# A change to a kernel

A Trainium2 kernel in Tile for eight cores. Each change is traced through the code before it is run; then its result is given, and at the end why.

## The inputs

From the reference program:

~~~python
D_MODEL = 1024
BATCH = 1
SEQ = 1024
DEPTH = 1
CHUNK = 64
DN_HEADS = 4
DN_DK = 128
DN_DV = 128
DN_CONV = 4
SG_GROUPS = 4
SG_GROUP_DIM = 128
SG_BLOCK = 128
FFN_DIM = 2816
FFN_CONV = 3
LN_EPS = 1e-5
RMS_EPS = 1e-6
L2_EPS = 1e-6
DEEPNORM_ALPHA = (2 * DEPTH) ** 0.25
DEEPNORM_BETA = (8 * DEPTH) ** -0.25
QK_W = DN_HEADS * DN_DK
V_W = DN_HEADS * DN_DV
SG_W = SG_GROUPS * SG_GROUP_DIM
IN_SPLIT_SIZES = (2 * QK_W + V_W, V_W, DN_HEADS, DN_HEADS, 2 * SG_W, 2 * D_MODEL)
IN_COLS = sum(IN_SPLIT_SIZES)
kernel_name = "hybrid_deltanet_spatialgate_convffn_deepnorm"
_first_inputs = setup_float32
_narrow_inputs = setup_float32
~~~

The reference program's inputs, by name, type and shape, before any split over the cores:

~~~text
x: bfloat16 [1, 1024, 1024]
w_in: bfloat16 [1, 1024, 5128]
conv_qkv: bfloat16 [1, 4, 1536]
a_log: bfloat16 [1, 4]
dt_bias: bfloat16 [1, 4]
dn_norm_w: bfloat16 [1, 128]
w_branch_a: bfloat16 [1, 512, 1024]
sg_ln_g: bfloat16 [1, 512]
sg_ln_b: bfloat16 [1, 512]
w_spatial: bfloat16 [1, 4, 128, 128]
b_spatial: bfloat16 [1, 4, 128]
w_branch_b: bfloat16 [1, 512, 1024]
w_out: bfloat16 [1, 1024, 1024]
ln1_g: bfloat16 [1, 1024]
ln1_b: bfloat16 [1, 1024]
w_up: bfloat16 [1, 1024, 5632]
conv_ffn: bfloat16 [1, 3, 5632]
w_down: bfloat16 [1, 2816, 1024]
ln2_g: bfloat16 [1, 1024]
ln2_b: bfloat16 [1, 1024]
~~~

## The kernel

This version passes the check below. Parts that the changes do not touch are left out, as marked.

~~~python
import numpy as np
import ml_dtypes
import concourse.bass as bass
from concourse import mybir
from concourse.libnrt import PhysicalAddress, logical_to_physical_core_id, get_dma_mask_from_physical
BF = mybir.dt.bfloat16
F32 = mybir.dt.float32
ACT = mybir.ActivationFunctionType
OP = mybir.AluOpType
POOL = mybir.EngineType.Pool
SP = mybir.EngineType.SP
ALPHA = 2.0 ** 0.25
FT = 11
def input_shard_spec():
    return {
        "a_log": (None, "hbm"),
        "dt_bias": (None, "hbm"),
        "sg_ln_g": (None, "hbm"),
        "sg_ln_b": (None, "hbm"),
        "w_spatial": (None, "hbm", None, None),
        "b_spatial": (None, "hbm", None),
        "w_branch_a": (None, None, "hbm"),
# ... lines 23 to 26 left out
def route(arm, r):
    phys = logical_to_physical_core_id(arm.logical - arm.logical % 8 + r)
    return PhysicalAddress.from_phys(phys), get_dma_mask_from_physical(int(arm) % 128, phys)
def lanes(arm, src, dst):
    base = arm.logical - arm.logical % 8
    a = logical_to_physical_core_id(base + src)
    b = logical_to_physical_core_id(base + dst)
    return bin(get_dma_mask_from_physical(a, b)).count("1")
def const_tables():
    i = np.arange(128)
    J, I = np.meshgrid(i, i, indexing="ij")
# ... lines 38 to 47 left out
def kernel(tc, ins, outs):
# ... lines 49 to 68 left out
    with ExitStack() as es:
        cst = es.enter_context(tc.sbuf_pool(name="cst", bufs=1))
        def T(shape, dt, name):
            return cst.tile(shape, dt, name=name)
# ... lines 73 to 80 left out
        st_r = T([128, 4], F32, "st_r")
# ... lines 82 to 88 left out
        onesB = T([128, 128], BF, "onesB")
# ... lines 90 to 96 left out
        c1 = ph1.enter_context(tc.sbuf_pool(name="c1", bufs=1))
        wk = ph1.enter_context(tc.sbuf_pool(name="w1", bufs=2))
        pmm = ph1.enter_context(tc.psum_pool(name="pmm", bufs=2))
        pdn = ph1.enter_context(tc.psum_pool(name="pdn", bufs=4))
        ptr = ph1.enter_context(tc.psum_pool(name="ptr", bufs=2))
        def T1(shape, dt, name):
            return c1.tile(shape, dt, name=name)
        queue = []
        pend = []
        late = []
        slots = []
        def free():
            return len(slots) < 2 or slots[-2][0]
        def fill(n):
            for _ in range(n):
                if not queue or (queue[0][0] and not free()):
                    return
                queue.pop(0)[1]()
        def burn(n):
            while queue and n > 0:
                queue.pop(0)[1]()
                n -= 1
        def flush():
            while pend:
                pend.pop(0)()
        def settle():
            flush()
            while late:
                late.pop(0)()
        def MM(state=None):
            if state is None:
                settle()
                state = [True]
            elif not free():
                settle()
            slots.append(state)
            return pmm.tile([128, 512], F32, name="mm")
        def DN():
            return pdn.tile([128, 512], F32, name="dn")
        def TR():
            return ptr.tile([128, 1024], BF, name="tr")
        def blk(t, it):
            return t[:, it, :]
        def pb(t, it):
            return t[:, it * 128:(it + 1) * 128]
        def chs(t, it):
            c, h = it // 2, it % 2
            return t[:, h, c * 128:(c + 1) * 128]
        def flat(t):
            return t[:].rearrange("p a b -> p (a b)")
        dve.memset(onesB[:], 1.0)
# ... lines 148 to 159 left out
        act.dma_start(out=cw_raw[:], in_=ins["conv_qkv"][0].rearrange("j (s c) -> j s c", s=3)[:, :, bass.ds(ap256, 256)])
        def wload(off, n, at, splits=1):
            t = at.rearrange("p (a n) -> p a n", a=8)
            src = w_in[:, bass.ds(off, n)].rearrange("(a p) c -> p a c", p=128)
            for i in range(splits):
                a0, a1 = 8 * i // splits, 8 * (i + 1) // splits
                sp.dma_start(out=t[:, a0:a1, :], in_=src[:, a0:a1, :])
            return t
        w_k = wload(sp.snap(512 + p256), 256, arena2[:, 0:2048], 2)
        w_v = wload(sp.snap(1024 + p256), 256, arena2[:, 4096:6144])
        w_q = wload(p256, 256, arena2[:, 2048:4096])
        w_vs = wload(sp.snap(2568 + p256), 256, arena2[:, 8192:10240])
        w_u = wload(sp.snap(2056 + p256), 256, arena2[:, 10240:12288])
        w_z = wload(sp.snap(1536 + p256), 256, arena2[:, 6144:8192])
# ... lines 174 to 183 left out
        w_gb = wload(sp.snap(4104 + p512), 512, arena[:, 4096:8192], 2)
        w_ga = wload(sp.snap(3080 + p512), 512, arena[:, 0:4096], 2)
# ... lines 186 to 195 left out
        def late_loads():
            for i in range(2):
                sp.dma_start(out=wo[:, 2 * i:2 * i + 2, :], in_=ins["w_out"][0].rearrange("(a p) c -> p a c", p=128)[:, 2 * i:2 * i + 2, :])
            for i, nm in enumerate(("ln1_g", "ln1_b")):
                sp.dma_start(out=gb_raw[8 * i:8 * i + 8, :], in_=ins[nm][0].rearrange("(a c) -> a c", c=128))
            for i in range(2):
                sp.dma_start(out=cf_raw[33 * i:33 * i + 33, :], in_=ins["conv_ffn"][0][:, bass.ds(sp.snap(2816 * i + p1408), 1408)].rearrange("j (a c) -> j a c", c=128))
        CH = ((0, 3), (3, 6), (6, 9), (9, 11))
        wup = [t.rearrange("p (a s c) -> p a s c", a=8, s=2) for t in (wup0[:, 0:6144], wup0[:, 6144:12288], arena2[:, 0:6144], arena2[:, 6144:10240])]
        wu_src = ins["w_up"][0].rearrange("(a p) (s c) -> p a s c", p=128, s=2)
        def after(load, ins):
            tc.add_manual_dep(load.ins, ins.ins.name, mybir.DependencyInfo(mybir.DependencyClass.Sync, mybir.DependencyReason.DATA), reason="pace the loads")
        def load_up(j, dep=None):
            a0, a1 = CH[j]
            off = sp.snap(p1408 + 128 * a0)
            for q in range(0, 8, 2):
                for i in range(2):
                    ld = sp.dma_start(out=wup[j][:, q:q + 2, i, :], in_=wu_src[:, q:q + 2, i, bass.ds(off, (a1 - a0) * 128)])
                    if dep is not None:
                        after(ld, dep)
                        dep = None
# ... lines 217 to 228 left out
        sems = list(cc.sems)
        def xchg(dst, src, sem):
            for arm in tc.SwitchCoreId([POOL], n=128):
                pa, mask = route(arm, arm.logical % 8 ^ 1)
                cc.remote_dma(dst, src, remote_sem=sem, pid=pa.pnc, routing_id=pa.rid, dma_engine_mask=mask)
                n = bin(mask).count("1")
            cc.wait_inc(sem, n, acquire=[dst])
        hpF = T1([128, 4], F32, "hpF")
        ea = T1([128, 2], F32, "ea")
        junk1 = T1([128, 1], F32, "junk1")
# ... lines 239 to 244 left out
        xT = T1([128, 8, 259], BF, "xT")
# ... lines 246 to 256 left out
        dve.tensor_scalar(out=xh[:], in0=x_halo[:], scalar1=hmask[:, 0:1], scalar2=None, op0=OP.mult)
        tr = TR()
        pe.transpose(tr[:, 0:24], xh[:], ident[0:24, 0:24])
        dve.tensor_copy(xT[:, :, 0:3], tr[:, 0:24].rearrange("p (t a) -> p a t", a=8))
        done = set()
        def need(key):
            while key not in done:
                settle()
                burn(1)
        def group(mms, evac, key=None):
            box, state = [], [False]
            def end():
                state[0] = True
                done.add(key)
            def out():
                rest = evac(box[0])
                if callable(rest):
                    late.append(lambda: (rest(), end()))
                else:
                    end()
            def run(f, last):
                if not box:
                    box.append(MM(state))
                f(box[0])
                if last:
                    pend.append(out)
            for i, f in enumerate(mms):
                queue.append((i == 0, lambda f=f, last=i == len(mms) - 1: run(f, last)))
        def mm_cm(w, n, lo=3, width=256):
            return [lambda ps, kt=kt: pe.matmul(ps[:, 0:width], lhsT=w[:, kt, n * 128:(n + 1) * 128], rhs=xT[:, kt, lo:lo + width], start=kt == 0, stop=kt == 7) for kt in range(8)]
        def mm_tm(w, c):
            return [lambda ps, kt=kt: pe.matmul(ps[:, 0:256], lhsT=xT[:, kt, 3 + c * 128:131 + c * 128], rhs=w[:, kt, :], start=kt == 0, stop=kt == 7) for kt in range(8)]
        cw = T1([128, 3, 2, 4], BF, "cw")
        dgw = T1([128, 3, 8, 128], BF, "dgw")
        kT = T1([128, 2, 256], BF, "kT")
        qT = T1([128, 2, 256], BF, "qT")
        vT = T1([128, 2, 256], BF, "vT")
        raws = {(sg, h): T1([128, 259], BF, f"raw{sg}{h}") for sg in range(3) for h in range(2)}
        def diag(seg, eng):
            eng.tensor_tensor(out=dgw[:, seg, :, :], in0=ident.unsqueeze(1).to_broadcast([128, 8, 128]), in1=cw[:, seg, :, :].rearrange("p h j -> p (h j)").unsqueeze(2).to_broadcast([128, 8, 128]), op=OP.mult)
        def proj_group(seg, w, h):
            group(mm_cm(w, h, 0, 259), lambda ps: act.copy(raws[seg, h][:], ps[:, 0:259]))
        def conv_mms(seg, h):
            return [lambda ps, j=j: pe.matmul(ps[:, 0:256], lhsT=dgw[:, seg, h * 4 + j, :], rhs=raws[seg, h][:, j:j + 256], start=j == 0, stop=j == 3) for j in range(4)]
        def silu2(ps, dst, h):
            th = wk.tile([128, 256], BF, name="th")
            act.activation(out=th[:], in_=ps[:, 0:256], func=ACT.Tanh, scale=0.5)
            return lambda: dve.scalar_tensor_tensor(out=dst[:, h, :], in0=th[:], scalar=1.0, in1=ps[:, 0:256], op0=OP.add, op1=OP.mult)
        def conv_group(seg, dst, key):
            for h in range(2):
                group(conv_mms(seg, h), lambda ps, h=h: silu2(ps, dst, h), key + str(h))
        proj_group(1, w_k, 0)
        fill(8)
        psb = DN()
        for c in range(2):
            for kt in range(8):
                pe.matmul(psb[:, c * 4:c * 4 + 4], lhsT=xT[:, kt, 3 + c * 128:131 + c * 128], rhs=w_ba[:, kt, :, :].rearrange("p a b -> p (a b)"), start=kt == 0, stop=kt == 7)
        Y = T1([128, 2, 4], F32, "Y")
        psbv = psb[:, 0:8].rearrange("p (c f) -> p c f", c=2)
        dve.tensor_scalar(out=Y[:, :, 0:2], in0=psbv[:, :, 0:2], scalar1=-1.0, scalar2=None, op0=OP.mult)
        dve.tensor_tensor(out=Y[:, :, 2:4], in0=psbv[:, :, 2:4], in1=hpF[:, 0:2].unsqueeze(1).to_broadcast([128, 2, 2]), op=OP.add)
        spv = T1([128, 2, 4], F32, "spv")
        act.activation(out=spv[:], in_=Y[:], func=ACT.Softplus)
        act.activation(out=junk1[:], in_=onesB[:, 0:1], func=ACT.Exp)
        tr = TR()
# ... lines 322 to 332 left out
        dve.tensor_copy(g3[:, 0, :], gsf)
        dve.tensor_tensor(out=gr[:, 0, :], in0=gsf, in1=g3[:, 0, :], op=OP.subtract)
        dve.tensor_copy(g3[:, 1, :], gr[:, 0, :])
        dve.tensor_tensor(out=g3[:, 2, :], in0=gr[:, 0, :], in1=g3[:, 1, :], op=OP.subtract)
        sb = gsf[:, 4:8]
        flush()
        proj_group(1, w_k, 1)
        fill(8)
        flush()
        D = [T1([128, 4, 128], BF, f"D{n}") for n in range(2)]
        pg = DN()
        for m, lt in ((0, triB), (1, onesB[:])):
            for t in range(3):
                pe.matmul(pg[:, 4 * m:4 * m + 4], lhsT=lt, rhs=g3[:, t, 0:4], start=t == 0, stop=t == 2)
        G = T1([128, 8], F32, "G")
        dve.tensor_copy(G[:], pg[:, 0:8])
        def decay_mm(n):
            p = DN()
            for it in range(4):
                for t in range(3):
                    pe.matmul(pb(p, it), lhsT=g3[:, t, it:it + 1].to_broadcast([128, 128]), rhs=triB, start=t == 0, stop=False)
                for t in range(2 if n == 0 else 0):
                    pe.matmul(pb(p, it), lhsT=g3[:, t, 4 + it:5 + it].to_broadcast([128, 128]), rhs=ident, start=False, stop=False)
                pe.matmul(pb(p, it), lhsT=ident, rhs=(mS, mI)[n], start=False, stop=True)
            return p
        def decay_exp(n, p):
            for it in range(4):
                act.activation(out=blk(D[n], it), in_=pb(p, it), func=ACT.Exp, bias=G[:, it:it + 1], scale=-1.0)
        pd0 = decay_mm(0)
        psk = MM(), MM()
        for h in range(2):
            for f in conv_mms(1, h):
                f(psk[h])
        decay_exp(0, pd0)
        for h in range(2):
            silu2(psk[h], kT, h)()
        proj_group(2, w_v, 0)
        proj_group(2, w_v, 1)
        proj_group(0, w_q, 0)
        proj_group(0, w_q, 1)
        conv_group(2, vT, "v")
        conv_group(0, qT, "q")
        burn(10)
        sq = wk.tile([128, 2, 256], BF, name="sq")
        ss = DN()
        kk = DN()
        for h in range(2):
            dve.tensor_tensor(out=sq[:, h, :], in0=kT[:, h, :], in1=kT[:, h, :], op=OP.mult)
            for it in (h, 2 + h):
                pe.matmul(pb(kk, it), lhsT=chs(kT, it), rhs=chs(kT, it), start=True, stop=True)
            for it in (h, 2 + h):
                pe.matmul(ss[:, it:it + 1], lhsT=chs(sq, it), rhs=onesB[:, 0:1], start=True, stop=True)
        pd1 = decay_mm(1)
        burn(8)
        sse = T1([128, 8], F32, "sse")
        r2 = T1([128, 4], F32, "r2")
        dve.tensor_scalar(out=sse[:, 0:4], in0=ss[:, 0:4], scalar1=4e-6, scalar2=None, op0=OP.add)
        dve.reciprocal(out=r2[:], in_=sse[:, 0:4])
        r2s = T1([128, 4], F32, "r2s")
        dve.tensor_copy(r2s[:, 0:2], r2[:, 0:2])
        dve.tensor_scalar(out=r2s[:, 2:4], in0=r2[:, 2:4], scalar1=-1.0, scalar2=None, op0=OP.mult)
        LT = T1([128, 4, 128], BF, "LT")
# ... lines 395 to 397 left out
        def cs(t, c):
            return t[:, 2 * c:2 * c + 2, :]
        def cv(ap):
            return ap.rearrange("p (a b) -> p a b", a=2)
        trt = TR()
        for c in range(2):
            for it in (2 * c, 2 * c + 1):
                dve.scalar_tensor_tensor(out=blk(LT, it), in0=pb(kk, it), scalar=r2s[:, it:it + 1], in1=blk(D[0], it), op0=OP.mult, op1=OP.mult)
            dve.tensor_tensor(out=cs(LTs[0], c), in0=cs(LT, c), in1=lev[0].unsqueeze(1).to_broadcast([128, 2, 128]), op=OP.mult)
            V[c] = wk.tile([128, 2, 128], BF, name=f"V{c}")
            dve.tensor_tensor(out=V[c][:], in0=I2, in1=cs(LTs[0], c), op=(OP.subtract, OP.add)[c])
            for h in range(2):
                pe.transpose(pb(trt, 2 * c + h), blk(V[c], h), ident)
            Tm[c] = wk.tile([128, 2, 128], BF, name=f"Tm{c}")
            act.copy(flat(Tm[c]), trt[:, 256 * c:256 * c + 256])
        flush()
        decay_exp(1, pd1)
        burn(6)
        L4 = lambda i: lev[i].unsqueeze(1).to_broadcast([128, 4, 128])
        dve.tensor_tensor(out=LTs[1][:], in0=LT[:], in1=L4(1), op=OP.mult)
        dve.tensor_tensor(out=LTs[2][:], in0=LT[:], in1=L4(2), op=OP.mult)
        for i in range(3, 7):
            pool.tensor_tensor(out=LTs[i][:], in0=LT[:], in1=L4(i), op=OP.mult)
        e1 = T1([128, 4], F32, "e1")
        e2 = T1([128, 4], F32, "e2")
        eq = T1([128, 4], F32, "eq")
        gl = T1([128, 4], F32, "gl")
        bet = T1([128, 4], F32, "bet")
        R1 = T1([128, 4], F32, "R1")
        E2 = T1([128, 4], F32, "E2")
        rin = T1([128, 8], F32, "rin")
        vsc = T1([128, 4], F32, "vsc")
        kds = T1([128, 4], F32, "kds")
# ... lines 431 to 435 left out
        AqT = T1([128, 4, 128], BF, "AqT")
        eqd = T1([128, 4, 128], BF, "eqd")
        zg = T1([128, 2, 2, 128], BF, "zg")
        def small_exps():
            dve.tensor_tensor(out=R1[:], in0=G[:, 0:4], in1=sb, op=OP.add)
            dve.tensor_tensor(out=E2[:], in0=G[:, 0:4], in1=G[:, 4:8], op=OP.subtract)
            act.activation(out=e1[:], in_=R1[:], func=ACT.Exp, scale=-1.0)
            act.activation(out=e2[:], in_=E2[:], func=ACT.Exp)
            act.activation(out=eq[:], in_=G[:, 0:4], func=ACT.Exp, scale=-1.0)
            act.activation(out=gl[:], in_=G[:, 4:8], func=ACT.Exp, scale=-1.0)
            act.activation(out=bet[:], in_=sb, func=ACT.Exp, scale=-1.0)
        nwh = T1([128, 128], BF, "nwh")
        pool.tensor_scalar(out=nwh[:], in0=nw[:], scalar1=0.5, scalar2=None, op0=OP.mult)
        def z_evac(c):
            def f(ps):
                th = wk.tile([128, 256], BF, name="zt")
                act.activation(out=th[:], in_=ps[:, 0:256], func=ACT.Tanh, scale=0.5)
                def rest():
                    zs = wk.tile([128, 256], BF, name="zs")
                    dve.scalar_tensor_tensor(out=zs[:], in0=th[:], scalar=1.0, in1=ps[:, 0:256], op0=OP.add, op1=OP.mult)
                    for h in range(2):
                        pool.tensor_tensor(out=zg[:, c, h, :], in0=zs[:, h * 128:(h + 1) * 128], in1=nwh[:], op=OP.mult)
                return rest
            return f
        vs = T1([128, 2, 256], F32, "vs")
        bst = T1([128, 2, 6], F32, "bst")
        st = T1([128, 2, 2], F32, "st")
        uT = T1([128, 2, 256], BF, "uT")
        def vs_evac(c):
            def f(ps):
                act.activation(out=vs[:, c, :], in_=ps[:, 0:256], func=ACT.Gelu_apprx_tanh)
                def rest():
                    dve.bn_stats(out=bst[:, c, :], in_=vs[:, c, :])
                    dve.bn_aggr(out=st[:, c, :], in_=bst[:, c, :])
                    if c == 1:
                        xchg(st_r[:], st[:].rearrange("p c f -> p (c f)"), sems[1])
                return rest
            return f
        def u_evac(gI):
            def f(ps):
                act.activation(out=uT[:, gI, :], in_=ps[:, 0:256], func=ACT.Gelu_apprx_tanh)
            return f
        ta = T1([128, 4, 256], BF, "ta")
        tb = T1([128, 4, 256], BF, "tb")
        def gate_evac(dst, n):
            def f(ps):
                act.activation(out=dst[:, n, :], in_=ps[:, 0:256], func=ACT.Tanh, scale=0.5)
            return f
        for c in range(2):
            group(mm_tm(w_vs, c), vs_evac(c), "st" if c else None)
        for gI in range(2):
            group(mm_cm(w_u, gI), u_evac(gI))
        for c in range(2):
            group(mm_tm(w_z, c), z_evac(c))
        for n in range(4):
            group(mm_cm(w_gb, n), gate_evac(tb, n))
        for n in range(4):
            group(mm_cm(w_ga, n), gate_evac(ta, n))
        def inv_level(i, mid, last=False):
            X = DN(), DN()
            for h in range(2):
                pe.matmul(pb(X[0], h), lhsT=blk(LTs[i], h), rhs=Tm[0][:, h, :], start=True, stop=True)
            for h in range(2):
                pe.matmul(pb(X[1], h), lhsT=ident, rhs=ident, start=True, stop=False)
                pe.matmul(pb(X[1], h), lhsT=blk(LTs[i], 2 + h), rhs=Tm[1][:, h, :], start=False, stop=True)
            Xp = [wk.tile([128, 2, 128], BF, name=f"Xp{c}") for c in range(2)]
            dve.tensor_tensor(out=Xp[0][:], in0=I2, in1=cv(X[0][:, 0:256]), op=OP.subtract)
            act.copy(flat(Xp[1]), X[1][:, 0:256])
            while late:
                late.pop(0)()
            mid()
            fill(4)
            P = DN(), DN()
            w = 256 if last else 512
            for c in range(2):
                for h in range(2):
                    pe.matmul(pb(P[c], h), lhsT=blk(Xp[c], h), rhs=V[c][:, h, :], start=True, stop=True)
                    if not last:
                        pe.matmul(pb(P[c], 2 + h), lhsT=V[c][:, h, :], rhs=blk(Xp[c], h), start=True, stop=True)
            for c in range(2):
                t = wk.tile([128, 4, 128], BF, name=f"VT{c}")
                (dve.tensor_copy, act.copy)[c](flat(t)[:, 0:w], P[c][:, 0:w])
                V[c], Tm[c] = t[:, 0:2, :], t[:, 2:4, :]
            flush()
            fill(6)
        trk = [None, None]
        def bc4(col):
            return col.unsqueeze(2).to_broadcast([128, 4, 128])
        D1r = T1([128, 4, 128], BF, "D1r")
        EQ = T1([128, 4, 128], BF, "EQ")
        def k_tiles():
            small_exps()
            for t in range(2):
                trk[t] = TR()
                for it in range(4):
                    pe.transpose(pb(trk[t], it), chs(kT, it), ident)
            dve.tensor_tensor(out=kds[:], in0=e2[:], in1=r2[:], op=OP.mult)
            pool.tensor_tensor(out=rin[:, 0:4], in0=sse[:, 0:4], in1=phalf[:, 0:4], op=OP.pow)
            pool.tensor_tensor(out=vsc[:], in0=rin[:, 0:4], in1=bet[:], op=OP.mult)
            pool.tensor_scalar(out=vsc[:], in0=vsc[:], scalar1=0.5, scalar2=None, op0=OP.mult)
            pool.tensor_tensor(out=glI[:], in0=ident.unsqueeze(1).to_broadcast([128, 4, 128]), in1=bc4(gl[:]), op=OP.mult)
            pool.tensor_tensor(out=eqd[:], in0=ident.unsqueeze(1).to_broadcast([128, 4, 128]), in1=bc4(eq[:]), op=OP.mult)
            pool.tensor_tensor(out=D1r[:], in0=D[1][:], in1=bc4(r2[:]), op=OP.mult)
        def k_scaled(its):
            for it in its:
                act.activation(out=blk(kbg, it), in_=pb(trk[0], it), func=ACT.Copy, scale=e1[:, it:it + 1])
                dve.tensor_scalar(out=blk(kd, it), in0=pb(trk[1], it), scalar1=kds[:, it:it + 1], scalar2=None, op0=OP.mult)
        def v_tiles():
            need("v1")
            trk[1] = TR()
            for it in range(4):
                pe.transpose(pb(trk[1], it), chs(vT, it), ident)
        def v_scaled(its):
            for it in its:
                dve.tensor_scalar(out=blk(vb, it), in0=pb(trk[1], it), scalar1=vsc[:, it:it + 1], scalar2=None, op0=OP.mult)
        sqq = T1([128, 2, 256], BF, "sqq")
        inv_level(1, k_tiles)
        inv_level(2, lambda: k_scaled((0, 1)))
        inv_level(3, lambda: k_scaled((2, 3)))
        inv_level(4, v_tiles)
        inv_level(5, lambda: v_scaled((0, 1)))
        inv_level(6, lambda: v_scaled((2, 3)), last=True)
        need("q1")
        pool.tensor_tensor(out=sqq[:], in0=qT[:], in1=qT[:], op=OP.mult)
        late_loads()
        for i, nm in enumerate(("ln1_g", "ln1_b", "ln2_g", "ln2_b")):
            sp.dma_start(out=lnp[:, i, :], in_=ins[nm][0].partition_broadcast(128))
        U = T1([128, 4, 128], BF, "U")
        W = T1([128, 4, 128], BF, "W")
# ... lines 565 to 572 left out
        AT = T1([128, 2, 128], BF, "AT")
# ... lines 574 to 584 left out
        act.copy(flat(B0), pb_[:, 0:256])
        fill(6)
        ab_s = T([128, 2, 256], BF, "ab_s")
        pA, pB = DN(), DN()
        for h in range(2):
            pe.matmul(pb(pA, h), lhsT=blk(A0, h), rhs=blk(AT, h), start=True, stop=True)
        for h in range(2):
            pe.matmul(pb(pB, h), lhsT=blk(AT, h), rhs=blk(B0, h), start=True, stop=False)
            pe.matmul(pb(pB, h), lhsT=blk(kd, 2 + h), rhs=blk(U, 2 + h), start=False, stop=True)
        dve.tensor_copy(ab_s[:, :, 0:128], cv(pA[:, 0:256]))
        ab_done = act.copy(ab_s[:, :, 128:256], cv(pB[:, 0:256]))
        for arm in tc.SwitchCoreId([POOL], n=128):
            r = arm.logical % 8
            for t in range(r + 2, 8, 2):
                pa, mask = route(arm, t)
                cc.remote_dma(ab_r[:, r // 2, :, :], ab_s[:], remote_sem=sems[0], pid=pa.pnc, routing_id=pa.rid, dma_engine_mask=mask)
        for arm in tc.SwitchCoreId([POOL], n=128):
            r = arm.logical % 8
            if r >= 2:
                cc.wait_inc(sems[0], sum(lanes(arm, t, r) for t in range(r % 2, r, 2)), acquire=[ab_r[:]])
        load_up(0, ab_done)
        sgT = T1([128, 2, 128], BF, "sgT")
        vn = T1([128, 2, 256], BF, "vn")
        obT = T([128, 2, 256], BF, "obT")
        def sg_norm():
            tr = TR()
            for gI in range(2):
                pe.transpose(pb(tr, gI), wsp[:, gI, :], ident)
            dve.tensor_tensor(out=sgT[:], in0=tr[:, 0:256].rearrange("p (a b) -> p a b", a=2), in1=triB.unsqueeze(1).to_broadcast([128, 2, 128]), op=OP.mult)
            stv, strv = st[:], st_r[:].rearrange("p (c f) -> p c f", c=2)
            sm = wk.tile([128, 2, 2], F32, name="sm")
            dve.tensor_tensor(out=sm[:], in0=stv, in1=strv, op=OP.add)
            df = wk.tile([128, 2], F32, name="df")
            dve.tensor_tensor(out=df[:], in0=stv[:, :, 0], in1=strv[:, :, 0], op=OP.subtract)
            dq = wk.tile([128, 2], F32, name="dq")
            dve.scalar_tensor_tensor(out=dq[:], in0=df[:], scalar=0.25, in1=df[:], op0=OP.mult, op1=OP.mult)
            var = wk.tile([128, 2], F32, name="var")
            dve.scalar_tensor_tensor(out=var[:], in0=sm[:, :, 1], scalar=0.5, in1=dq[:], op0=OP.mult, op1=OP.add)
            mu = wk.tile([128, 2], F32, name="mu")
            dve.tensor_scalar(out=mu[:], in0=sm[:, :, 0], scalar1=0.5, scalar2=None, op0=OP.mult)
            ve = wk.tile([128, 2], F32, name="ve")
            pool.tensor_scalar(out=ve[:], in0=var[:], scalar1=1e-5, scalar2=None, op0=OP.add)
            rs = wk.tile([128, 2], F32, name="rs")
            pool.tensor_tensor(out=rs[:], in0=ve[:], in1=nhalf[:, 0:2], op=OP.pow)
            for c in range(2):
                dve.tensor_scalar(out=vn[:, c, :], in0=vs[:, c, :], scalar1=mu[:, c:c + 1], scalar2=rs[:, c:c + 1], op0=OP.subtract, op1=OP.mult)
            dve.tensor_tensor(out=vn[:], in0=vn[:], in1=sgg[:].unsqueeze(1).to_broadcast([128, 2, 256]), op=OP.mult)
            dve.tensor_tensor(out=vn[:], in0=vn[:], in1=sgb[:].unsqueeze(1).to_broadcast([128, 2, 256]), op=OP.add)
        def sg_mix():
            for gI in range(2):
                ps = MM()
                for c in range(2):
                    pe.matmul(pb(ps, c), lhsT=vn[:, c, gI * 128:(gI + 1) * 128], rhs=sgT[:, gI, :], start=True, stop=False)
                    pe.matmul(pb(ps, c), lhsT=onesB[0:1, :], rhs=bsp[0:1, gI * 128:(gI + 1) * 128], start=False, stop=True)
                dve.tensor_tensor(out=obT[:, gI, :], in0=ps[:, 0:256], in1=uT[:, gI, :], op=OP.mult)
            xchg(ob_r[:], obT[:], sems[2])
        settle()
        need("st")
        sg_norm()
        pq = MM()
        for it in range(4):
            pe.matmul(pb(pq, it), lhsT=chs(kT, it), rhs=chs(qT, it), start=True, stop=True)
        dve.tensor_tensor(out=flat(AqT), in0=pq[:], in1=flat(D1r), op=OP.mult)
        pe_ = DN()
        pe.matmul(pe_[:], lhsT=onesB[:], rhs=flat(eqd), start=True, stop=True)
        act.copy(flat(EQ), pe_[:])
        fill(8)
        for c in range(2):
            dve.tensor_tensor(out=cs(qE, c), in0=qT[:, :, c * 128:(c + 1) * 128], in1=cs(EQ, c), op=OP.mult)
# ... lines 654 to 656 left out
        QT = T1([128, 4, 128], BF, "QT")
        OU = T1([128, 4, 128], BF, "OU")
# ... lines 659 to 666 left out
        for it in range(4):
            pe.matmul(pb(po, it), lhsT=blk(AqT, it), rhs=blk(U, it), start=True, stop=it < 2)
            if it >= 2:
                pe.matmul(pb(po, it), lhsT=blk(QT, it), rhs=blk(B0, it - 2), start=False, stop=True)
        for h in range(2):
            pe.matmul(pb(pq, h), lhsT=blk(A0, h), rhs=blk(QT, 2 + h), start=True, stop=True)
        QA = T1([128, 2, 128], BF, "QA")
        dve.tensor_copy(flat(QA), pq[:, 0:256])
        act.copy(flat(OU), po[:])
        sg_mix()
        burn(8)
        settle()
        S_ = ab_r[:, 0, :, 128:256]
        for i in (1, 2):
            ps = DN()
            for h in range(2):
                pe.matmul(pb(ps, h), lhsT=ab_r[:, i, h, 0:128], rhs=S_[:, h, :], start=True, stop=False)
                pe.matmul(pb(ps, h), lhsT=ident, rhs=ab_r[:, i, h, 128:256], start=False, stop=True)
            S = wk.tile([128, 2, 128], BF, name="S")
            dve.tensor_copy(flat(S), ps[:, 0:256])
            S_ = S
            fill(4)
# ... lines 689 to 693 left out
        oaT = T([128, 2, 2, 128], BF, "oaT")
# ... lines 695 to 697 left out
        for c in range(2):
            cc2 = slice(2 * c, 2 * c + 2)
            for it in (2 * c, 2 * c + 1):
                junk = wk.tile([128, 128], BF, name="junk")
                act.activation(out=junk[:], in_=pb(po[c], it % 2), func=ACT.Square, accum_out=ms[:, it:it + 1])
            dve.scalar_tensor_tensor(out=mse[:, cc2], in0=ms[:, cc2], scalar=1.0 / 128, in1=ssq[:, cc2], op0=OP.mult, op1=OP.add)
            pool.tensor_tensor(out=ro[:, cc2], in0=mse[:, cc2], in1=nhalf[:, 0:2], op=OP.pow)
        burn(8)
        for c in range(2):
            for it in (2 * c, 2 * c + 1):
                dve.scalar_tensor_tensor(out=blk(og, it), in0=pb(po[c], it % 2), scalar=ro[:, it:it + 1], in1=zg[:, c, it % 2, :], op0=OP.mult, op1=OP.mult)
            tr = TR()
            for h in range(2):
                pe.transpose(pb(tr, h), blk(og, 2 * c + h), ident)
            act.copy(oaT[:, c, :, :], cv(tr[:, 0:256]))
            xchg(oa_r[:, c, :, :], oaT[:, c, :, :], sems[3 + 8 * c])
            burn(4)
        burn(200)
        settle()
        hB = T1([128, 2, 4, 128], BF, "hB")
        hA = T1([128, 2, 4, 128], BF, "hA")
        hT = T([128, 2, 4, 128], BF, "hT")
        for w, gate, dst in ((wb, tb, hB), (wa, ta, hA)):
            for c in range(2):
                ps = DN()
# ... lines 723 to 739 left out
        wk = es.enter_context(tc.sbuf_pool(name="w3", bufs=2))
        pall = es.enter_context(tc.psum_pool(name="pall", bufs=6))
        ptr = es.enter_context(tc.psum_pool(name="ptr3", bufs=2))
        def big():
            return pall.tile([128, 512], F32, name="big")
        def T3(shape, dt, name):
            return c3.tile(shape, dt, name=name)
        def TR():
            return ptr.tile([128, 1024], BF, name="tr")
# ... lines 749 to 754 left out
        def send_half(ps, c, i, recv, sem):
            cp = (act.copy, dve.tensor_copy)[i if c == 0 else 0](part_s[:, c, halves[i]], ps[i][:])
            xchg(recv[:, c, halves[i]], part_s[:, c, halves[i]], sem)
            return cp
        def add_in(ps, i, src):
            pe.matmul(ps[i][:], lhsT=ident, rhs=src[:, halves[i]], start=False, stop=True, skip_group_check=True)
        def stats(ps, eps):
            s6 = wk.tile([128, 2, 6], F32, name="s6")
            for i in range(2):
                dve.bn_stats(out=s6[:, i, :], in_=ps[i][:])
            mv = wk.tile([128, 2], F32, name="mv")
            dve.bn_aggr(out=mv[:], in_=s6[:].rearrange("p a b -> p (a b)"))
            v1 = wk.tile([128, 1], F32, name="v1")
            pool.tensor_scalar(out=v1[:], in0=mv[:, 1:2], scalar1=eps, scalar2=None, op0=OP.add)
            r1 = wk.tile([128, 1], F32, name="r1")
            pool.tensor_tensor(out=r1[:], in0=v1[:], in1=nhalf[:, 0:1], op=OP.pow)
            return mv, r1
        def normalize(ps, mv, r1):
            nm = wk.tile([128, 1], F32, name="nm")
            dve.scalar_tensor_tensor(out=nm[:], in0=mv[:, 0:1], scalar=-1.0, in1=r1[:], op0=OP.mult, op1=OP.mult)
            xn = wk.tile([128, 1024], BF, name="xn")
            act.activation(out=xn[:, halves[0]], in_=ps[0][:], func=ACT.Identity, scale=r1[:, 0:1], bias=nm[:, 0:1])
            dve.tensor_scalar(out=xn[:, halves[1]], in0=ps[1][:], scalar1=mv[:, 0:1], scalar2=r1[:, 0:1], op0=OP.subtract, op1=OP.mult)
            return xn
# ... lines 779 to 794 left out
        def keep_warm(n):
            for _ in range(n):
                pe.matmul(sy[0, 0][:, 0:256], lhsT=ident, rhs=cb[:, 0:256], start=True, stop=True)
# ... lines 798 to 805 left out
        for sI in range(2):
            sy[1, sI] = big()
        def up_mm(i, s, lo, hi):
            ps = sy[i, s]
            for kt in range(8):
                pe.matmul(ps[:, lo:hi], lhsT=wup[i // 3][:, kt, s, i % 3 * 128:i % 3 * 128 + 128], rhs=x1T[:, kt, lo:hi], start=kt == 0, stop=kt == 7)
        NA = 3
# ... lines 813 to 833 left out
        for arm in tc.SwitchCoreId([POOL], n=128):
            r = arm.logical % 8
            if r >= 2:
                cc.wait_inc(sems[6], lanes(arm, r - 2, r), acquire=[hal_r[:]])
        aT = T3([128, FT, 256], BF, "aT")
        def conv3(i, s):
            ps = sy[i, s]
            t = wk.tile([128, 256], F32, name=f"ft{s}")
            act.activation(out=t[:], in_=ps[:, 0:256], func=ACT.Copy, scale=fw[:, s, 0, i:i + 1])
            y = wk.tile([128, 256], F32 if s == 0 else BF, name=f"fy{s}")
            dve.scalar_tensor_tensor(out=t[:], in0=ps[:, 1:257], scalar=fw[:, s, 1, i:i + 1], in1=t[:], op0=OP.mult, op1=OP.add)
            dve.scalar_tensor_tensor(out=y[:], in0=ps[:, 2:258], scalar=fw[:, s, 2, i:i + 1], in1=t[:], op0=OP.mult, op1=OP.add)
            sy[i, s] = y
        def glu(i):
            sa = wk.tile([128, 256], BF, name="sa")
            act.activation(out=sa[:], in_=sy[i, 0][:], func=ACT.Silu)
            dve.tensor_tensor(out=aT[:, i, :], in0=sa[:], in1=sy[i, 1][:], op=OP.mult)
            if i < 8:
                c, h = i // 4, slice(i % 4 * 256, i % 4 * 256 + 256)
                pool.tensor_tensor(out=x1[:, c, h], in0=xns[c][:, h], in1=lnp[:, 0, h], op=OP.mult)
                pool.tensor_tensor(out=x1[:, c, h], in0=x1[:, c, h], in1=lnp[:, 1, h], op=OP.add)
                pool.tensor_scalar(out=x1[:, c, h], in0=x1[:, c, h], scalar1=ALPHA, scalar2=None, op0=OP.mult)
# ... lines 856 to 881 left out
        def dn_mm(c, i, a0=0, a1=FT):
            for a in range(a0, a1):
                pe.matmul(pss[c][i][:], lhsT=aT[:, a, c * 128:(c + 1) * 128], rhs=wdn[:, a, halves[i]], start=a == 0, stop=a == FT - 1)
        def dn_send(c, i):
            send_half(pss[c], c, i, dn_r, sems[(7, 8, 14, 15)[2 * c + i]])
        def norm_out(c):
            mv, r1 = stats(pss[c], 1e-5)
            ts = []
            for i, h in enumerate(halves):
                t = wk.tile([128, 512], BF, name=f"to{i}")
                dve.scalar_tensor_tensor(out=t[:], in0=pss[c][i][:], scalar=mv[:, 0:1], in1=lnp[:, 2, h], op0=OP.subtract, op1=OP.mult)
                ts.append(t)
            u = wk.tile([128, 512], BF, name="uo")
            act.activation(out=u[:], in_=ts[0][:], func=ACT.Copy, scale=r1[:, 0:1])
            dve.tensor_tensor(out=x1[:, c, halves[0]], in0=u[:], in1=lnp[:, 3, halves[0]], op=OP.add)
            dve.scalar_tensor_tensor(out=x1[:, c, halves[1]], in0=ts[1][:], scalar=r1[:, 0:1], in1=lnp[:, 3, halves[1]], op0=OP.mult, op1=OP.add)
        def gather(c):
            for arm in tc.SwitchCoreId([POOL], n=128):
                r_ = arm.logical % 8
                if r_ >= 2:
                    pa, mask = route(arm, 0)
                    h = halves[r_ % 2]
                    cc.remote_dma(y_all[:, r_ // 2 - 1, c, h], x1[:, c, h], remote_sem=sems[16 + 2 * c + r_ % 2], pid=pa.pnc, routing_id=pa.rid, dma_engine_mask=mask)
        def store(c):
            for arm in tc.SwitchCoreId([POOL, SP], n=128):
                if arm.logical % 8 == 0:
                    sp.dma_start(out=ov[:, c, :], in_=x1[:, c, :])
                    for i, h in enumerate(halves):
                        cc.wait_inc(sems[16 + 2 * c + i], sum(lanes(arm, t, 0) for t in range(2 + i, 8, 2)), acquire=[y_all[:]])
                        sp.dma_start(out=ov[:, 2 + c::2, h], in_=y_all[:, :, c, h])
        def add_all(c):
            for i in range(2):
                add_in(pss[c], i, x1[:, c, :])
            for i in range(2):
                add_in(pss[c], i, dn_r[:, c, :])
# ... lines 917 to 935 left out
~~~

## The check

Each version is built for the chip and then run in the instruction-level simulator with its race detector on. The run must end, and the outputs must be finite and agree with the reference within bounds. A version can fail by a data race, a semaphore race, a deadlock, NaN or inf, wrong values, a read of memory that it has not written, or a refusal by the build. The simulator fills memory that was never written with NaN and refuses most reads of bytes that still belong to an earlier tile. Tile gives a tile its slot at its first write; tiles of one tag take their slots in the order in which the code first writes them, while other ready work may be reordered; a deadlock over slots is found when the kernel is built.

## Change 1, to the kernel above

~~~diff
--- before.py
+++ after.py
@@ -105,11 +105,14 @@
         pend = []
         late = []
         slots = []
-        def free():
-            return len(slots) < 2 or slots[-2][0]
+        now = [0]
+        def free(wait=0):
+            return len(slots) < 2 or (slots[-2][0] is not None and slots[-2][0] <= now[0] - wait)
+        def step():
+            now[0] += 1
         def fill(n):
             for _ in range(n):
-                if not queue or (queue[0][0] and not free()):
+                if not queue or (queue[0][0] and not free(1)):
                     return
                 queue.pop(0)[1]()
         def burn(n):
@@ -126,7 +129,7 @@
         def MM(state=None):
             if state is None:
                 settle()
-                state = [True]
+                state = [now[0]]
             elif not free():
                 settle()
             slots.append(state)
@@ -264,9 +267,9 @@
                 settle()
                 burn(1)
         def group(mms, evac, key=None):
-            box, state = [], [False]
+            box, state = [], [None]
             def end():
-                state[0] = True
+                state[0] = now[0]
                 done.add(key)
             def out():
                 rest = evac(box[0])
@@ -282,10 +285,10 @@
                     pend.append(out)
             for i, f in enumerate(mms):
                 queue.append((i == 0, lambda f=f, last=i == len(mms) - 1: run(f, last)))
-        def mm_cm(w, n, lo=3, width=256):
-            return [lambda ps, kt=kt: pe.matmul(ps[:, 0:width], lhsT=w[:, kt, n * 128:(n + 1) * 128], rhs=xT[:, kt, lo:lo + width], start=kt == 0, stop=kt == 7) for kt in range(8)]
+        def mm_cm(w, n, lo=3, width=256, at=0):
+            return [lambda ps, kt=kt: pe.matmul(ps[:, at:at + width], lhsT=w[:, kt, n * 128:(n + 1) * 128], rhs=xT[:, kt, lo:lo + width], start=kt == 0, stop=kt == 7) for kt in range(8)]
         def mm_tm(w, c):
-            return [lambda ps, kt=kt: pe.matmul(ps[:, 0:256], lhsT=xT[:, kt, 3 + c * 128:131 + c * 128], rhs=w[:, kt, :], start=kt == 0, stop=kt == 7) for kt in range(8)]
+            return [lambda ps, kt=kt: pe.matmul(ps[:, c * 256:c * 256 + 256], lhsT=xT[:, kt, 3 + c * 128:131 + c * 128], rhs=w[:, kt, :], start=kt == 0, stop=kt == 7) for kt in range(8)]
         cw = T1([128, 3, 2, 4], BF, "cw")
         dgw = T1([128, 3, 8, 128], BF, "dgw")
         kT = T1([128, 2, 256], BF, "kT")
@@ -294,19 +297,19 @@
         raws = {(sg, h): T1([128, 259], BF, f"raw{sg}{h}") for sg in range(3) for h in range(2)}
         def diag(seg, eng):
             eng.tensor_tensor(out=dgw[:, seg, :, :], in0=ident.unsqueeze(1).to_broadcast([128, 8, 128]), in1=cw[:, seg, :, :].rearrange("p h j -> p (h j)").unsqueeze(2).to_broadcast([128, 8, 128]), op=OP.mult)
-        def proj_group(seg, w, h):
-            group(mm_cm(w, h, 0, 259), lambda ps: act.copy(raws[seg, h][:], ps[:, 0:259]))
-        def conv_mms(seg, h):
-            return [lambda ps, j=j: pe.matmul(ps[:, 0:256], lhsT=dgw[:, seg, h * 4 + j, :], rhs=raws[seg, h][:, j:j + 256], start=j == 0, stop=j == 3) for j in range(4)]
-        def silu2(ps, dst, h):
-            th = wk.tile([128, 256], BF, name="th")
-            act.activation(out=th[:], in_=ps[:, 0:256], func=ACT.Tanh, scale=0.5)
-            return lambda: dve.scalar_tensor_tensor(out=dst[:, h, :], in0=th[:], scalar=1.0, in1=ps[:, 0:256], op0=OP.add, op1=OP.mult)
+        def proj_group(seg, w, h, cp=act.copy):
+            group(mm_cm(w, h, 0, 259), lambda ps: cp(raws[seg, h][:], ps[:, 0:259]))
+        def conv_mms(seg, h, at=0):
+            return [lambda ps, j=j: pe.matmul(ps[:, at:at + 256], lhsT=dgw[:, seg, h * 4 + j, :], rhs=raws[seg, h][:, j:j + 256], start=j == 0, stop=j == 3) for j in range(4)]
+        def silu2(ps, dst):
+            th = wk.tile([128, 512], BF, name="th")
+            n = dst.shape[-1]
+            act.activation(out=th[:, 0:n], in_=ps[:, 0:n], func=ACT.Tanh, scale=0.5)
+            return lambda: dve.scalar_tensor_tensor(out=dst, in0=th[:, 0:n], scalar=1.0, in1=ps[:, 0:n], op0=OP.add, op1=OP.mult)
         def conv_group(seg, dst, key):
-            for h in range(2):
-                group(conv_mms(seg, h), lambda ps, h=h: silu2(ps, dst, h), key + str(h))
+            group(conv_mms(seg, 0) + conv_mms(seg, 1, 256), lambda ps: silu2(ps, flat(dst)), key)
         proj_group(1, w_k, 0)
-        fill(8)
+        burn(8)
         psb = DN()
         for c in range(2):
             for kt in range(8):
@@ -337,7 +340,7 @@
         sb = gsf[:, 4:8]
         flush()
         proj_group(1, w_k, 1)
-        fill(8)
+        burn(8)
         flush()
         D = [T1([128, 4, 128], BF, f"D{n}") for n in range(2)]
         pg = DN()
@@ -358,15 +361,34 @@
         def decay_exp(n, p):
             for it in range(4):
                 act.activation(out=blk(D[n], it), in_=pb(p, it), func=ACT.Exp, bias=G[:, it:it + 1], scale=-1.0)
+        e1 = T1([128, 4], F32, "e1")
+        e2 = T1([128, 4], F32, "e2")
+        eq = T1([128, 4], F32, "eq")
+        gl = T1([128, 4], F32, "gl")
+        bet = T1([128, 4], F32, "bet")
+        R1 = T1([128, 4], F32, "R1")
+        E2 = T1([128, 4], F32, "E2")
+        def small_exps():
+            dve.tensor_tensor(out=R1[:], in0=G[:, 0:4], in1=sb, op=OP.add)
+            dve.tensor_tensor(out=E2[:], in0=G[:, 0:4], in1=G[:, 4:8], op=OP.subtract)
+            act.activation(out=e1[:], in_=R1[:], func=ACT.Exp, scale=-1.0)
+            act.activation(out=e2[:], in_=E2[:], func=ACT.Exp)
+            act.activation(out=eq[:], in_=G[:, 0:4], func=ACT.Exp, scale=-1.0)
+            act.activation(out=gl[:], in_=G[:, 4:8], func=ACT.Exp, scale=-1.0)
+            act.activation(out=bet[:], in_=sb, func=ACT.Exp, scale=-1.0)
         pd0 = decay_mm(0)
         psk = MM(), MM()
         for h in range(2):
             for f in conv_mms(1, h):
                 f(psk[h])
+        pd1 = decay_mm(1)
         decay_exp(0, pd0)
         for h in range(2):
-            silu2(psk[h], kT, h)()
-        proj_group(2, w_v, 0)
+            silu2(psk[h], kT[:, h, :])()
+        decay_exp(1, pd1)
+        small_exps()
+        act.activation(out=junk1[:], in_=onesB[:, 0:1], func=ACT.Gelu_apprx_tanh)
+        proj_group(2, w_v, 0, dve.tensor_copy)
         proj_group(2, w_v, 1)
         proj_group(0, w_q, 0)
         proj_group(0, w_q, 1)
@@ -382,7 +404,6 @@
                 pe.matmul(pb(kk, it), lhsT=chs(kT, it), rhs=chs(kT, it), start=True, stop=True)
             for it in (h, 2 + h):
                 pe.matmul(ss[:, it:it + 1], lhsT=chs(sq, it), rhs=onesB[:, 0:1], start=True, stop=True)
-        pd1 = decay_mm(1)
         burn(8)
         sse = T1([128, 8], F32, "sse")
         r2 = T1([128, 4], F32, "r2")
@@ -411,20 +432,12 @@
             Tm[c] = wk.tile([128, 2, 128], BF, name=f"Tm{c}")
             act.copy(flat(Tm[c]), trt[:, 256 * c:256 * c + 256])
         flush()
-        decay_exp(1, pd1)
         burn(6)
         L4 = lambda i: lev[i].unsqueeze(1).to_broadcast([128, 4, 128])
         dve.tensor_tensor(out=LTs[1][:], in0=LT[:], in1=L4(1), op=OP.mult)
         dve.tensor_tensor(out=LTs[2][:], in0=LT[:], in1=L4(2), op=OP.mult)
         for i in range(3, 7):
             pool.tensor_tensor(out=LTs[i][:], in0=LT[:], in1=L4(i), op=OP.mult)
-        e1 = T1([128, 4], F32, "e1")
-        e2 = T1([128, 4], F32, "e2")
-        eq = T1([128, 4], F32, "eq")
-        gl = T1([128, 4], F32, "gl")
-        bet = T1([128, 4], F32, "bet")
-        R1 = T1([128, 4], F32, "R1")
-        E2 = T1([128, 4], F32, "E2")
         rin = T1([128, 8], F32, "rin")
         vsc = T1([128, 4], F32, "vsc")
         kds = T1([128, 4], F32, "kds")
@@ -436,61 +449,40 @@
         AqT = T1([128, 4, 128], BF, "AqT")
         eqd = T1([128, 4, 128], BF, "eqd")
         zg = T1([128, 2, 2, 128], BF, "zg")
-        def small_exps():
-            dve.tensor_tensor(out=R1[:], in0=G[:, 0:4], in1=sb, op=OP.add)
-            dve.tensor_tensor(out=E2[:], in0=G[:, 0:4], in1=G[:, 4:8], op=OP.subtract)
-            act.activation(out=e1[:], in_=R1[:], func=ACT.Exp, scale=-1.0)
-            act.activation(out=e2[:], in_=E2[:], func=ACT.Exp)
-            act.activation(out=eq[:], in_=G[:, 0:4], func=ACT.Exp, scale=-1.0)
-            act.activation(out=gl[:], in_=G[:, 4:8], func=ACT.Exp, scale=-1.0)
-            act.activation(out=bet[:], in_=sb, func=ACT.Exp, scale=-1.0)
         nwh = T1([128, 128], BF, "nwh")
         pool.tensor_scalar(out=nwh[:], in0=nw[:], scalar1=0.5, scalar2=None, op0=OP.mult)
-        def z_evac(c):
-            def f(ps):
-                th = wk.tile([128, 256], BF, name="zt")
-                act.activation(out=th[:], in_=ps[:, 0:256], func=ACT.Tanh, scale=0.5)
-                def rest():
-                    zs = wk.tile([128, 256], BF, name="zs")
-                    dve.scalar_tensor_tensor(out=zs[:], in0=th[:], scalar=1.0, in1=ps[:, 0:256], op0=OP.add, op1=OP.mult)
-                    for h in range(2):
-                        pool.tensor_tensor(out=zg[:, c, h, :], in0=zs[:, h * 128:(h + 1) * 128], in1=nwh[:], op=OP.mult)
-                return rest
-            return f
+        def z_evac(ps):
+            th = wk.tile([128, 512], BF, name="th")
+            act.activation(out=th[:], in_=ps[:], func=ACT.Tanh, scale=0.5)
+            def rest():
+                zs = wk.tile([128, 4, 128], BF, name="zs")
+                dve.scalar_tensor_tensor(out=flat(zs), in0=th[:], scalar=1.0, in1=ps[:], op0=OP.add, op1=OP.mult)
+                pool.tensor_tensor(out=zg[:].rearrange("p c h d -> p (c h) d"), in0=zs[:], in1=nwh[:].unsqueeze(1).to_broadcast([128, 4, 128]), op=OP.mult)
+            return rest
         vs = T1([128, 2, 256], F32, "vs")
         bst = T1([128, 2, 6], F32, "bst")
         st = T1([128, 2, 2], F32, "st")
         uT = T1([128, 2, 256], BF, "uT")
-        def vs_evac(c):
-            def f(ps):
-                act.activation(out=vs[:, c, :], in_=ps[:, 0:256], func=ACT.Gelu_apprx_tanh)
-                def rest():
+        def vs_evac(ps):
+            act.activation(out=flat(vs), in_=ps[:], func=ACT.Gelu_apprx_tanh)
+            def rest():
+                for c in range(2):
                     dve.bn_stats(out=bst[:, c, :], in_=vs[:, c, :])
                     dve.bn_aggr(out=st[:, c, :], in_=bst[:, c, :])
-                    if c == 1:
-                        xchg(st_r[:], st[:].rearrange("p c f -> p (c f)"), sems[1])
-                return rest
-            return f
-        def u_evac(gI):
-            def f(ps):
-                act.activation(out=uT[:, gI, :], in_=ps[:, 0:256], func=ACT.Gelu_apprx_tanh)
-            return f
+                xchg(st_r[:], st[:].rearrange("p c f -> p (c f)"), sems[1])
+            return rest
+        def u_evac(ps):
+            act.activation(out=flat(uT), in_=ps[:], func=ACT.Gelu_apprx_tanh)
         ta = T1([128, 4, 256], BF, "ta")
         tb = T1([128, 4, 256], BF, "tb")
         def gate_evac(dst, n):
-            def f(ps):
-                act.activation(out=dst[:, n, :], in_=ps[:, 0:256], func=ACT.Tanh, scale=0.5)
-            return f
-        for c in range(2):
-            group(mm_tm(w_vs, c), vs_evac(c), "st" if c else None)
-        for gI in range(2):
-            group(mm_cm(w_u, gI), u_evac(gI))
-        for c in range(2):
-            group(mm_tm(w_z, c), z_evac(c))
-        for n in range(4):
-            group(mm_cm(w_gb, n), gate_evac(tb, n))
-        for n in range(4):
-            group(mm_cm(w_ga, n), gate_evac(ta, n))
+            return lambda ps: act.activation(out=dst[:, n:n + 2, :].rearrange("p n t -> p (n t)"), in_=ps[:], func=ACT.Tanh, scale=0.5)
+        group(mm_tm(w_vs, 0) + mm_tm(w_vs, 1), vs_evac, "st")
+        group(mm_cm(w_u, 0) + mm_cm(w_u, 1, at=256), u_evac)
+        group(mm_tm(w_z, 0) + mm_tm(w_z, 1), z_evac)
+        for w, dst in ((w_gb, tb), (w_ga, ta)):
+            for n in (0, 2):
+                group(mm_cm(w, n) + mm_cm(w, n + 1, at=256), gate_evac(dst, n))
         def inv_level(i, mid, last=False):
             X = DN(), DN()
             for h in range(2):
@@ -501,6 +493,7 @@
             Xp = [wk.tile([128, 2, 128], BF, name=f"Xp{c}") for c in range(2)]
             dve.tensor_tensor(out=Xp[0][:], in0=I2, in1=cv(X[0][:, 0:256]), op=OP.subtract)
             act.copy(flat(Xp[1]), X[1][:, 0:256])
+            step()
             while late:
                 late.pop(0)()
             mid()
@@ -516,6 +509,7 @@
                 t = wk.tile([128, 4, 128], BF, name=f"VT{c}")
                 (dve.tensor_copy, act.copy)[c](flat(t)[:, 0:w], P[c][:, 0:w])
                 V[c], Tm[c] = t[:, 0:2, :], t[:, 2:4, :]
+            step()
             flush()
             fill(6)
         trk = [None, None]
@@ -524,7 +518,6 @@
         D1r = T1([128, 4, 128], BF, "D1r")
         EQ = T1([128, 4, 128], BF, "EQ")
         def k_tiles():
-            small_exps()
             for t in range(2):
                 trk[t] = TR()
                 for it in range(4):
@@ -541,7 +534,7 @@
                 act.activation(out=blk(kbg, it), in_=pb(trk[0], it), func=ACT.Copy, scale=e1[:, it:it + 1])
                 dve.tensor_scalar(out=blk(kd, it), in0=pb(trk[1], it), scalar1=kds[:, it:it + 1], scalar2=None, op0=OP.mult)
         def v_tiles():
-            need("v1")
+            need("v")
             trk[1] = TR()
             for it in range(4):
                 pe.transpose(pb(trk[1], it), chs(vT, it), ident)
@@ -552,10 +545,11 @@
         inv_level(1, k_tiles)
         inv_level(2, lambda: k_scaled((0, 1)))
         inv_level(3, lambda: k_scaled((2, 3)))
-        inv_level(4, v_tiles)
-        inv_level(5, lambda: v_scaled((0, 1)))
-        inv_level(6, lambda: v_scaled((2, 3)), last=True)
-        need("q1")
+        inv_level(4, lambda: None)
+        inv_level(5, v_tiles)
+        inv_level(6, lambda: v_scaled((0, 1, 2, 3)), last=True)
+        settle()
+        need("q")
         pool.tensor_tensor(out=sqq[:], in0=qT[:], in1=qT[:], op=OP.mult)
         late_loads()
         for i, nm in enumerate(("ln1_g", "ln1_b", "ln2_g", "ln2_b")):
@@ -592,7 +586,7 @@
             pe.matmul(pb(pB, h), lhsT=blk(AT, h), rhs=blk(B0, h), start=True, stop=False)
             pe.matmul(pb(pB, h), lhsT=blk(kd, 2 + h), rhs=blk(U, 2 + h), start=False, stop=True)
         dve.tensor_copy(ab_s[:, :, 0:128], cv(pA[:, 0:256]))
-        ab_done = act.copy(ab_s[:, :, 128:256], cv(pB[:, 0:256]))
+        act.copy(ab_s[:, :, 128:256], cv(pB[:, 0:256]))
         for arm in tc.SwitchCoreId([POOL], n=128):
             r = arm.logical % 8
             for t in range(r + 2, 8, 2):
@@ -602,7 +596,6 @@
             r = arm.logical % 8
             if r >= 2:
                 cc.wait_inc(sems[0], sum(lanes(arm, t, r) for t in range(r % 2, r, 2)), acquire=[ab_r[:]])
-        load_up(0, ab_done)
         sgT = T1([128, 2, 128], BF, "sgT")
         vn = T1([128, 2, 256], BF, "vn")
         obT = T([128, 2, 256], BF, "obT")
@@ -639,8 +632,6 @@
                 dve.tensor_tensor(out=obT[:, gI, :], in0=ps[:, 0:256], in1=uT[:, gI, :], op=OP.mult)
             xchg(ob_r[:], obT[:], sems[2])
         settle()
-        need("st")
-        sg_norm()
         pq = MM()
         for it in range(4):
             pe.matmul(pb(pq, it), lhsT=chs(kT, it), rhs=chs(qT, it), start=True, stop=True)
@@ -673,8 +664,10 @@
         QA = T1([128, 2, 128], BF, "QA")
         dve.tensor_copy(flat(QA), pq[:, 0:256])
         act.copy(flat(OU), po[:])
+        need("st")
+        sg_norm()
+        burn(16)
         sg_mix()
-        burn(8)
         settle()
         S_ = ab_r[:, 0, :, 128:256]
         for i in (1, 2):
@@ -709,9 +702,10 @@
             tr = TR()
             for h in range(2):
                 pe.transpose(pb(tr, h), blk(og, 2 * c + h), ident)
-            act.copy(oaT[:, c, :, :], cv(tr[:, 0:256]))
+            oa_done = act.copy(oaT[:, c, :, :], cv(tr[:, 0:256]))
             xchg(oa_r[:, c, :, :], oaT[:, c, :, :], sems[3 + 8 * c])
             burn(4)
+        load_up(0, oa_done)
         burn(200)
         settle()
         hB = T1([128, 2, 4, 128], BF, "hB")
~~~

### Trace

**Step 1. Hunks in order.**
- `free`, `step`, `fill`, `MM`: slot states become times in `now`; `fill` asks for one step of age. Touches the order in tag `mm` (`pmm`, two banks).
- `group`: state starts `None`; `end` stores a time.
- `mm_cm`, `mm_tm`, `conv_mms`: column offset 256 for the second half of a bank.
- `proj_group` takes a copy function; `silu2` takes an AP; `conv_group` makes one group with key `"v"` or `"q"`.
- Two `fill(8)` become `burn(8)`.
- `small_exps`, `decay_mm(1)`, `decay_exp(1, …)` move up; a Gelu write to `junk1` is added.
- z, vs, u and gate groups are paired: 16 matmuls each. `zt` goes; `th` is [128, 512], `zs` is [128, 4, 128].
- `inv_level` gains two `step()`; `v_tiles` and `v_scaled` move later; a `settle()` is added.
- `load_up(0)` moves behind `oa_done`; `sg_norm` moves behind `QA`/`OU`; `burn(8)` becomes `burn(16)` before `sg_mix`.

**Step 2. Does the `mm` rotation ever take a bank whose readers come later?** The first trips: k0 and k1 each burn 8 and close through `flush()`, at time 0. `psk = MM(), MM()` follows with states `[0]`. `free()` tests `is not None`, so time 0 is a closed state. The queue then holds v0, v1, q0, q1 (8 each), conv v and conv q (8 each). `burn(10)` runs v0 and 2 of v1 over the psk banks, whose `silu2` reads are already issued. `burn(8)` finishes v1; q0 meets `slots[-2]` = v0 with `None`, so `MM` settles and both copies are issued first. `burn(6)` completes q0. The order holds so far.

**Step 3. The levels by hand.**
- Level 1: now=1, `fill(4)` starts q1 (v1 closed at 0). now=2, q0 closes at 2; `fill(6)` finishes q1 and stops, 2 <= 1 being false.
- Level 2: now=3, conv v starts. now=4, q1 closes at 4; conv v finishes.
- Level 3: now=5, conv q starts. now=6, the tanh of v is issued and its product goes to `late`; conv q finishes; vs is blocked by conv v's `None`.
- Level 4: now=7, `late` writes `vT`, done has `"v"`. now=8, the tanh of q; vs runs 6.
- Level 5: now=9, `qT` written, `"q"` done; `v_tiles` finds `"v"`. vs reaches 10, then 16.
- Level 6: now=11, u starts (conv q closed at 9), 4. now=12, vs's Gelu; u reaches 10.

The new `settle()` does the `bn_stats` pair and the `st` exchange, closing vs at 12. Neither `need("q")` nor the later `need("st")` can spin: both keys are in `done` by then.

**Step 4. Could `MM()` without a state land on a half-run group after the levels?** `fill(6)` after `B0` completes u; any fill in the omitted lines only does so sooner. The z head needs `slots[-2]` = vs at 12 <= 11, which is false. `settle()` closes u at 12; `pq` takes vs's bank. `fill(8)` is blocked by u at 12. `pq` is written once and read into `AqT`, before `burn(16)`. A `burn(4)` in the omitted lines starts z on u's bank, `free()` without wait being true; `burn(16)` runs z's other 12 matmuls and then 4 of gb's first group, on pq's bank. In `sg_mix`, the first `MM()` settles z, tanh and product both; it takes z's bank, and the second takes the same bank after the first tile's read, gb's first group keeping pq's. All readers of the tiles they replace precede them. The suspected cycle over slots is not there.

**Step 5. Paired accumulation in one bank.** In `conv_mms(seg, 0) + conv_mms(seg, 1, 256)` the second half's `start=True` falls in the same 2 KiB bank. The Trainium skill's PSUM page states that such a first matmul clears bits, not data, over the bank. The first half has had its `stop` (four or eight matmuls, sequential in the queue), so nothing accumulates there again. Columns 0:256 and 256:512 are 512 fp32, exactly a bank. The 259-wide projection stays alone. No partial sum is lost.

**Step 6. Layouts.** `flat(dst)` of [128, 2, 256] puts h at 256·h, matching `at=256`. `mm_tm` puts c at `c * 256`, matching `vs` [c, 256]. For z, column 256c+128h+d meets `zg` as `(c h) d`, and `nwh` broadcasts over four blocks. Gates: n and n+1 go to `dst[:, n:n + 2, :]`. `silu2` on `kT[:, h, :]` has n=256, writing and reading only `th[:, 0:n]`. Every index agrees.

**Step 7. Pool tag `th`, two slots.** conv v's `th` is written in level 3 and read in level 4; conv q's is written in level 4 and read in level 5; z's is written and read in one `settle`. At most two are open. In bytes, `th`+`zt` was 2·512+2·512 and `th` is now 2·1024; `zs` adds 1 KiB. The growth is small and the total cannot be formed.

**Step 8. Do the moved exponentials read written data?** `G` comes from `pg`, copied before `decay_mm(0)`; `sb` is a slice of `gsf`, used by the split into `g3` above. `e1`…`E2` are allocated before the calls. `decay_exp(1)` fills `D[1]` before `D1r`. `junk1` is a [128, 1] ScalarE write, legal. In tag `dn` the order is warm2, psb, pg, pd0, pd1, then kk and ss over psb and pg, whose printed reads are earlier; X over pd0 and pd1, both already read by `decay_exp`. Four slots suffice.

**Step 9. v tiles in the transposes.** `trk[1]` is retaken in level 5; the k tiles in it were read by `k_scaled` in levels 2 and 3. `vsc` is written in level 1. `vb` is complete for all four `it` in level 6, before its users below. `sg_norm`'s `TR()` comes after those reads.

**Step 10. New operands on engines.** `dve.tensor_copy` from PSUM to a bf16 SBUF tile is allowed to VectorE. The Pool product reads `zs` and `nwh`, both SBUF, so no PSUM reaches GpSimd.

**Step 11. Exchanges and the moved load.** The `st` exchange precedes `ab` on Pool, and `ob` follows; every core has the same sequence. The `ab` wait needs only sends from lower r of the same parity, and each core issues its sends before its wait, so there is no cycle. `sems[1]` keeps one increment pattern and one wait. `st_r` is read in `sg_norm` after the acquire. `load_up(0, oa_done)` waits on an earlier ScalarE copy (c=1) and is the only printed writer of `wup[0]`; its printed reader is `up_mm`, later. Whether an omitted line still names `ab_done` cannot be seen.

**Step 12. Weighing.** No printed line gives a failure. The riskiest access is `sg_mix`'s second `MM()` over z's bank; `settle()` in `MM` and the first tile's read before it close it. The forecast is that the version passes, with small remaining doubt about space and omitted lines.

Verdict before the run: it passes the check (chance of passing: 86 in 100).

### Result

The version passed the check.

## Why change 1 passed

A near version read memory that it had not written, or went out of bounds:

~~~text
concourse.bass_interp.WorkerFailure: Worker process crashed during simulation: 1 (exit code 1), 2 (exit code 1), 3 (exit code 1), 4 (exit code 1), 5 (exit code 1), 6 (exit code 1), 7 (exit code 1), 8 (exit code 1)
Worker 1 raised RuntimeError: Attempt to read data for sbuf tensor raw11_298 (id: 49) accessed memory that's uninitialized
(The other workers' errors are in this exception's `raised`, and on stderr.)
~~~

From that version to this one:

~~~diff
--- before.py
+++ after.py
@@ -310,5 +310,5 @@
             group(conv_mms(seg, 0) + conv_mms(seg, 1, 256), lambda ps: silu2(ps, flat(dst)), key)
         proj_group(1, w_k, 0)
-        fill(8)
+        burn(8)
         psb = DN()
         for c in range(2):
@@ -341,5 +341,5 @@
         flush()
         proj_group(1, w_k, 1)
-        fill(8)
+        burn(8)
         flush()
         D = [T1([128, 4, 128], BF, f"D{n}") for n in range(2)]
~~~

The easiest place to break is the new age test in `fill`: `free(1)` needs `slots[-2][0] <= now[0] - 1`, and before the first `step()` `now[0]` is 0. A state closed at 0 would have to be at most -1, so once two `mm` tiles exist, `fill` starts no new group until the first `step()`. `burn(8)` after `proj_group(1, w_k, 1)` pops the eight matmuls whatever the age, the following `flush()` issues the copy into `raws[1, 1]`, and only then does `conv_mms(1, h)` read it.

The near version has `fill(8)` there. Its message names `raw11`, which is `raws[1, 1]`, as never written: the k1 group stayed in the queue while the convolution, called directly, read its result. That `raw10` is not named suggests that the first `fill(8)` still ran. By the printed lines only k0 is in `slots` at the second one. With a full queue `fill` can decline only when two tiles are there, so another `MM()` must stand in the left-out lines, either before the first `fill(8)` or between the two.

The deciding rule comes from the code (the age test) and the message. The passing kernel before the change kept `fill(8)` safe because its `free()` read a plain closed flag.

The trace in hindsight. Step 2 decided it, with "k0 and k1 each burn 8 and close through `flush()`, at time 0", but it did not test what the replaced `fill(8)` would have done: 0 <= -1 is false. The level times in step 3 (4, 6 and 10 matmuls; closings at 2, 4, 7, 9, 12) recount correctly. Step 12 named `sg_mix` as the riskiest access; the near version's run points to `raw11` instead. Step 4 rested in part on left-out lines around `B0`, and step 11 left open whether an omitted line names `ab_done`; the pass settles that, along with step 7's space doubt. What a chip does is not run.

To carry over. When a readiness test gains a minimum age, evaluate it at clock zero for every call before the first tick. Check that work whose result is read directly is forced to run rather than offered to a filler that may decline.
